# A change to a kernel

A Trainium2 kernel in Tile for eight cores. Each change is traced through the code before it is run; then its result is given, and at the end why.

## The inputs

From the reference program:

~~~python
D_MODEL = 1024
BATCH = 1
SEQ = 1024
DEPTH = 1
EPS = 1e-5
D_SSD = D_MODEL
SSD_HEAD_DIM = 64
SSD_HEADS = D_SSD // SSD_HEAD_DIM
SSD_GROUPS = 2
SSD_HEADS_PER_GROUP = SSD_HEADS // SSD_GROUPS
SSD_STATE = 128
CONV_WIDTH = 4
CHUNK = 128
D_XBC = D_SSD + 2 * SSD_GROUPS * SSD_STATE
D_ATTN = D_MODEL
ATTN_HEADS = 8
ATTN_QK_DIM = 64
ATTN_V_DIM = D_ATTN // ATTN_HEADS
D_QK = ATTN_HEADS * 2 * ATTN_QK_DIM
Q_BLOCK = 128
D_MIX = D_SSD + D_ATTN
SPLITS = [D_SSD,
          D_SSD + D_XBC,
          D_SSD + D_XBC + SSD_HEADS,
          D_SSD + D_XBC + SSD_HEADS + D_QK,
          D_SSD + D_XBC + SSD_HEADS + 2 * D_QK,
          D_SSD + D_XBC + SSD_HEADS + 2 * D_QK + D_ATTN]
D_IN_PROJ = SPLITS[-1] + D_ATTN
kernel_name = 'hybrid_ssd_diffattn_block'
_drawn_inputs = setup_float32
def setup_float32(seed: int = 0) -> dict:
    key = jax.random.key(0)
    ks = jax.random.split(key, 18)
    f32 = jnp.float32
    x = jax.random.normal(ks[0], (BATCH, SEQ, D_MODEL), f32)
    norm_gain = 1.0 + 0.02 * jax.random.normal(ks[1], (DEPTH, D_MODEL), f32)
    w_in = jax.random.normal(ks[2], (DEPTH, D_MODEL, D_IN_PROJ), f32) * D_MODEL ** -0.5
    conv_w = jax.random.normal(ks[3], (DEPTH, CONV_WIDTH, D_XBC), f32) * CONV_WIDTH ** -0.5
    conv_b = 0.02 * jax.random.normal(ks[4], (DEPTH, D_XBC), f32)
    u = jax.random.uniform(ks[5], (DEPTH, SSD_HEADS), f32)
    dt0 = jnp.exp(u * (math.log(0.1) - math.log(0.001)) + math.log(0.001))
    dt_bias = dt0 + jnp.log(-jnp.expm1(-dt0))
    a_log = jnp.log(jax.random.uniform(ks[6], (DEPTH, SSD_HEADS), f32, 1.0, 16.0))
    d_skip = 1.0 + 0.1 * jax.random.normal(ks[7], (DEPTH, SSD_HEADS), f32)
    ssd_norm_gain = 1.0 + 0.02 * jax.random.normal(ks[8], (DEPTH, D_SSD), f32)
    lambda_q1 = 0.1 * jax.random.normal(ks[9], (DEPTH, ATTN_QK_DIM), f32)
    lambda_k1 = 0.1 * jax.random.normal(ks[10], (DEPTH, ATTN_QK_DIM), f32)
    lambda_q2 = 0.1 * jax.random.normal(ks[11], (DEPTH, ATTN_QK_DIM), f32)
    lambda_k2 = 0.1 * jax.random.normal(ks[12], (DEPTH, ATTN_QK_DIM), f32)
    subln_gain = 1.0 + 0.02 * jax.random.normal(ks[13], (DEPTH, ATTN_V_DIM), f32)
    w_out = jax.random.normal(ks[14], (DEPTH, D_MIX, D_MODEL), f32) * D_MIX ** -0.5
    final_norm_gain = 1.0 + 0.02 * jax.random.normal(ks[15], (D_MODEL,), f32)
    return {'x': x, 'norm_gain': norm_gain, 'w_in': w_in, 'conv_w': conv_w,
            'conv_b': conv_b, 'dt_bias': dt_bias, 'a_log': a_log, 'd_skip': d_skip,
            'ssd_norm_gain': ssd_norm_gain, 'lambda_q1': lambda_q1,
            'lambda_k1': lambda_k1, 'lambda_q2': lambda_q2, 'lambda_k2': lambda_k2,
            'subln_gain': subln_gain, 'w_out': w_out, 'final_norm_gain': final_norm_gain}
def setup_float32(seed=0):
    import zlib
    import numpy as np
    out = dict(_drawn_inputs(seed))
    spreads = {}
    factors = {'conv_b': 3.783,
     'ssd_norm_gain': 21.381,
     'lambda_q1': 35.295,
     'lambda_k1': 51.372,
     'lambda_k2': 29.048,
     'subln_gain': 39.536,
     'final_norm_gain': 8.181,
     'lambda_q2': 8.0}
    for name, (base, spread) in spreads.items():
        noise = np.random.default_rng([zlib.crc32(name.encode()), seed]).standard_normal(out[name].shape)
        drawn = base * np.exp(spread * noise) if base else spread * noise
        out[name] = __import__('jax').numpy.asarray(drawn.astype(out[name].dtype))
    for name, factor in factors.items():
        out[name] = (out[name] * factor).astype(out[name].dtype)
    return out
def setup_inputs():
    return {k: jnp.asarray(v).astype(jnp.bfloat16) for k, v in setup_float32(0).items()}
~~~

## The kernel

This version passes the check below.

~~~python
import ml_dtypes
import numpy as np
import concourse.bass as bass
from concourse import mybir
F32 = mybir.dt.float32
BF16 = mybir.dt.bfloat16
ALU = mybir.AluOpType
ACTF = mybir.ActivationFunctionType
PE = mybir.EngineType.PE
DVE = mybir.EngineType.DVE
ACT = mybir.EngineType.Activation
POOL = mybir.EngineType.Pool
NOSYNC = mybir.DependencyInfo(mybir.DependencyClass.NoSync, mybir.DependencyReason.DATA)
SYNC = mybir.DependencyInfo(mybir.DependencyClass.Sync, mybir.DependencyReason.DATA)
SHARD8 = ("core_a", "core_b", "hbm")
EPS = 1e-5
LAMBDA_INIT = 0.2
P = 128
HALF = 512
NEG = -1.0e30
OSC = 2.0 ** -8
OMAX = 1.6e18
OOVF = 3.4028235e38 * OSC * OSC
def input_shard_spec():
    return {
        "dt_bias": (None, SHARD8),
        "a_log": (None, SHARD8),
        "d_skip": (None, SHARD8),
    }
ORDER = """
d d d d d d a0 a0 a0 a0 a2 a2 a0 d d d d a2 a2 a3 a3 d d d a3 a3 a1 a1 a0 a0 a2 d d a0 a0 a1 a1 d d
t a0 d d a3 d d a2 a2 s0 s0 s0 s0 a7 a7 a2 a2 a1 s0 s0 s0 s0 a5 a5 a0 d d a4 a4 d d a3 a3 a4 a4 a1
a1 a4 a4 a5 a5 a2 s0 s0 s0 s0 s0 a0 a0 d d a5 a5 a4 a1 a1 a6 a6 a1 a6 a6 d d a5 d d a3 a3 s0 s0 a1
a6 a6 a6 d d d d a4 a4 a4 a4 a3 s0 s0 a5 a5 a5 a5 s1 s1 s1 s1 a3 a4 a4 a1 a1 a2 a7 a7 p0 a4 d d s1
s1 s1 s1 a2 a2 s1 s1 s1 s1 s1 a4 a3 a3 a5 a5 o0 o0 o0 a7 a7 a5 a4 a4 s1 s1 a7 a6 a6 a6 a6 o0 o0 a5
f0 f0 s1 s1 a5 a5 f0 f0 p1 a7 a7 a7 a7 a7 a7 o1 o1 o1 a7 o1 o1 a6 a6 a6 a7 a6 f1 f1 o2 o2 o2 a6 a6
a7 a7 f1 f1 o2 o2 f2 f2 f2 f2
"""
def _tables():
    i = np.arange(P)
    ident = np.eye(P, dtype=np.float32)
    triu = (i[:, None] <= i[None, :]).astype(np.float32)
    pat64 = (i[:, None] % 64 == i[None, :] % 64).astype(np.float32) / 1024.0
    pat32 = (i[:, None] % 32 == i[None, :] % 32).astype(np.float32) / 1024.0
    small = np.concatenate([ident, triu], axis=1).astype(ml_dtypes.bfloat16)
    pats = np.concatenate([pat64, pat32], axis=1)
    bias = (8.0 * 2.0 ** -(np.arange(8) + 1.0)).astype(np.float32)[:, None]
    mask = np.ones((8, 6), np.float32)
    mask[0, 0:3] = 0.0
    return small, pats, bias, mask
def kernel(tc, ins, outs):
    nc = tc.nc
    out = outs[0]
    x, w_in, w_out = ins["x"], ins["w_in"], ins["w_out"]
    small_np, pats_np, bias_np, mask_np = _tables()
    small_t = nc.inline_tensor(small_np, name="tbl_small")
    pats_t = nc.inline_tensor(pats_np, name="tbl_pats")
    bias_t = nc.inline_tensor(bias_np, name="tbl_bias")
    mask_t = nc.inline_tensor(mask_np, name="tbl_mask")
    pid = nc.partition_id()
    from contextlib import ExitStack
    with ExitStack() as es:
        const = es.enter_context(tc.sbuf_pool(name="const", bufs=1))
        work = es.enter_context(tc.sbuf_pool(name="work", bufs=2))
        psA = es.enter_context(tc.psum_pool(name="psA", bufs=2))
        psD = es.enter_context(tc.psum_pool(name="psD", bufs=2))
        psS = es.enter_context(tc.psum_pool(name="psS", bufs=2))
        psW = es.enter_context(tc.psum_pool(name="psW", bufs=2))
        es.enter_context(tc.manual_schedule(engines={PE, DVE, ACT, POOL, mybir.EngineType.SP}))
        def act(out_, in_, func, **kw):
            return nc.scalar.activation(out_, in_, func, **kw)
        def gated(inst, after):
            tc.add_manual_dep(inst.ins, after.ins.name, SYNC, reason="bandwidth order")
            return inst
        def chain(prev, cur):
            return cur
        def bc(ap, shape):
            return ap.to_broadcast(shape)
        def silu_tanh(out_, z, t):
            nc.vector.scalar_tensor_tensor(out_, t, 1.0, z, ALU.add, ALU.mult)
        wsec = {}
        def wtile(name, n):
            t = const.tile([P, 8, n], BF16, name=f"w_{name}")
            wsec[name] = t
            return t
        def wload(eng, dst, off, k0=0, k1=8):
            return eng.dma_start(out=dst, in_=w_in[0, k0 * P:k1 * P, off].rearrange("(k p) n -> p k n", p=P))
        w_bc = wtile("bc", 512)
        w4 = const.tile([P, 4, 8, 128], BF16, name="w4")
        w_q, w_k, w_xs, w_zs = (w4[:, i, :, :] for i in range(4))
        wn = wtile("n", 258)
        kT = [const.tile([P, HALF], BF16, name=f"kT{i}") for i in range(2)]
        vN = [const.tile([P, 4, P], BF16, name=f"vN{i}") for i in range(2)]
        snd_bc = const.tile([P, 8, 2, 2, 64], BF16, name="snd_bc")
        rcv_bc = const.tile([P, 2, 2, 8, 64], BF16, name="rcv_bc")
        rcv_s = [const.tile([P, 8, 64], BF16, name=f"rcv_s{i}") for i in range(2)]
        snd_s = [const.tile([P, 8, 64], BF16, name=f"snd_s{i}") for i in range(2)]
        PIECES = [(0, 64), (512, 32), (768, 32)]
        snd_a = [const.tile([P, 8, n], BF16, name=f"snd_a{i}") for i, (_, n) in enumerate(PIECES)]
        rcv_a = [const.tile([P, 8, n], BF16, name=f"rcv_a{i}") for i, (_, n) in enumerate(PIECES)]
        snd_o = [const.tile([P, n * 8], BF16, name=f"snd_o{i}") for i, (_, n) in enumerate(PIECES)]
        rcv_o = [w_bc] + [w4[:, 2 * i:2 * i + 2, :, :].rearrange("p a k n -> p (a k n)").rearrange("p (r f) -> p r f", r=8) for i in range(2)]
        st = const.tile([P, 2, P], F32, name="st")
        stb = const.tile([P, 9, P], BF16, name="stb")
        xT = [const.tile([P, 8, 8, 64], BF16, name=f"xT{i}") for i in range(2)]
        xsR = [const.tile([P, 3 + HALF], BF16, name=f"xsR{i}") for i in range(2)]
        D = [dict() for _ in range(2)]
        shared = [t[:] for t in xT + [rcv_bc] + rcv_s + rcv_a + rcv_o[:1]] + rcv_o[1:]
        cc = es.enter_context(tc.collective(replica_groups=[list(range(8))], shared_outs=shared, sems=11))
        sem_i = [0]
        def exchange(dst, src, **kw):
            s = cc.sems[sem_i[0]]
            sem_i[0] += 1
            inc = cc.remote_dma_broadcast_einops(dst, src, remote_sem=s, **kw)
            return lambda: cc.wait_inc(s, inc, acquire=[dst])
        xo = const.tile([P, 1024], BF16, name="xo")
        xh = const.tile([P, 1024], BF16, name="xh")
        ngrow = const.tile([8, P], BF16, name="ngrow")
        grow = const.tile([9, P], BF16, name="grow")
        cwr = const.tile([4, 640], BF16, name="cwr")
        hmask = const.tile([P, 1], F32, name="hmask")
        small = const.tile([P, 256], BF16, name="small")
        patsT = const.tile([P, 256], F32, name="patsT")
        cb_row = const.tile([P, 5, 128], BF16, name="cb_row")
        conv_w, conv_b = ins["conv_w"], ins["conv_b"]
        ident, triu = small[:, 0:128], small[:, 128:256]
        ones = const.tile([P, 1], BF16, name="ones")
        mhalf = const.tile([P, 8], F32, name="mhalf")
        nc.vector.memset(mhalf[:], -0.5)
        warm = const.tile([P, 1], F32, name="warm")
        act(warm[:], mhalf[:, 0:1], ACTF.Tanh)
        nc.vector.memset(cb_row[:], 0.0)
        nc.vector.memset(ones[:], 1.0)
        nc.sync.dma_start(out=xo[0:64, :], in_=x[0, bass.ds(pid * 64, 64), :])
        nc.scalar.dma_start(out=xo[64:128, :], in_=x[0, bass.ds(pid * 64 + HALF, 64), :])
        nc.sync.dma_start(out=small[:], in_=small_t[:, :])
        nc.scalar.dma_start(out=ngrow[:], in_=ins["norm_gain"][0, :].rearrange("(k p) -> k p", p=P))
        nc.scalar.dma_start(out=cwr[:, 128:640], in_=conv_w[0, :, 1024:1536])
        nc.scalar.dma_start(out=cb_row[0:1, 1:5, :].rearrange("o b p -> o (b p)"), in_=conv_b[0:1, 1024:1536])
        nc.gpsimd.dma_start(out=xh[0:3, :], in_=x[0, bass.ds((pid * 64 + 1021) % 1024, 3), :])
        nc.gpsimd.dma_start(out=xh[3:6, :], in_=x[0, bass.ds(pid * 64 + 509, 3), :])
        nc.gpsimd.dma_start(out=hmask[0:6, :], in_=mask_t[bass.ds(pid, 1), :].rearrange("a p -> p a"))
        slope = const.tile([P, 1], F32, name="slope")
        nc.gpsimd.dma_start(out=slope[:], in_=bias_t[bass.ds(pid, 1), 0].partition_broadcast(P))
        nc.gpsimd.dma_start(out=cwr[:, 0:128], in_=conv_w[0, :, bass.ds(pid * 128, 128)])
        nc.gpsimd.dma_start(out=cb_row[0:1, 0, :], in_=conv_b[0:1, bass.ds(pid * 128, 128)])
        nc.gpsimd.dma_start(out=grow[0:8, :], in_=ins["ssd_norm_gain"][0, :].rearrange("(k p) -> k p", p=P))
        nc.gpsimd.dma_start(out=grow[8:9, :], in_=ins["subln_gain"][0:1, :])
        for k0 in (0, 4):
            wload(nc.sync, w_bc[:, k0:k0 + 4, :], slice(2048, 2560), k0, k0 + 4)
        wload(nc.sync, w_q, bass.ds(pid * 128 + 2576, 128))
        dtb = const.tile([P, 2], BF16, name="dtb")
        alog = const.tile([P, 2], BF16, name="alog")
        dsk = const.tile([P, 1], BF16, name="dsk")
        lamv = const.tile([P, 4, 64], BF16, name="lamv")
        nc.sync.dma_start(out=dtb[:], in_=ins["dt_bias"][0, :].partition_broadcast(P))
        nc.sync.dma_start(out=alog[:], in_=ins["a_log"][0, :].partition_broadcast(P))
        for h in range(2):
            nc.sync.dma_start(out=dsk[h * 64:(h + 1) * 64, :], in_=ins["d_skip"][0, h:h + 1].partition_broadcast(64))
        for i, nm in enumerate(("lambda_q1", "lambda_k1", "lambda_q2", "lambda_k2")):
            nc.sync.dma_start(out=lamv[:, i, :], in_=ins[nm][0, :].partition_broadcast(P))
        nc.gpsimd.memset(st[:, 0, :], 0.0)
        nc.gpsimd.memset(stb[:, 0, :], 0.0)
        nc.gpsimd.memset(xsR[0][:, 0:3], 0.0)
        pats = {64: patsT[:, 0:128], 32: patsT[:, 128:256]}
        cols = const.tile([P, 52], F32, name="cols")
        diag = const.tile([P, 5, 4, P], BF16, name="diag")
        def build_diag(blocks):
            for b in blocks:
                for t in range(4):
                    c = 32 + 4 * b + t
                    nc.vector.tensor_scalar(diag[:, b, t, :], ident, cols[:, c:c + 1], 0.5, ALU.mult, ALU.mult)
        dtbf = const.tile([P, 2], F32, name="dtbf")
        dskf = const.tile([P, 1], F32, name="dskf")
        aneg = const.tile([P, 2], F32, name="aneg")
        lprod = const.tile([P, 2, 64], F32, name="lprod")
        lsum = const.tile([P, 2], F32, name="lsum")
        lneg = const.tile([P, 1], F32, name="lneg")
        lexp = const.tile([P, 2], F32, name="lexp")
        sgh = const.tile([P, 8], F32, name="sgh")
        ag4 = const.tile([P, 1], F32, name="ag4")
        def small_consts():
            nc.vector.tensor_copy(dtbf[:], dtb[:])
            nc.vector.tensor_copy(dskf[:], dsk[:])
            act(aneg[:], alog[:], ACTF.Exp)
            nc.vector.tensor_scalar(aneg[:], aneg[:], -1.0, None, ALU.mult)
            for i in range(2):
                nc.vector.tensor_tensor_reduce(lprod[:, i, :], lamv[:, 2 * i, :], lamv[:, 2 * i + 1, :], 1.0, 0.0, ALU.mult, ALU.add, lsum[:, i:i + 1])
            act(lexp[:], lsum[:], ACTF.Exp)
            nc.vector.scalar_tensor_tensor(lneg[:], lexp[:, 1:2], -LAMBDA_INIT, lexp[:, 0:1], ALU.add, ALU.subtract)
            nc.vector.tensor_scalar(lneg[:], lneg[:], OSC, None, ALU.mult)
            nc.vector.tensor_scalar(sgh[:], cols[:, 8:16], 0.5, None, ALU.mult)
            nc.vector.tensor_scalar(ag4[:], cols[:, 16:17], 0.5 * (1.0 - LAMBDA_INIT), None, ALU.mult)
        wo = const.tile([P, 16, 1024], BF16, name="wo")
        ss = work.tile([P, 2], F32, name="ss")
        junk = wo[:, 0, :]
        act(junk[:, 0:512], xo[:, 0:512], ACTF.Square, accum_out=ss[:, 0:1])
        nc.vector.tensor_tensor_reduce(junk[:, 512:1024], xo[:, 512:1024], xo[:, 512:1024], 1.0, 1024 * EPS, ALU.mult, ALU.add, ss[:, 1:2])
        ms = work.tile([P, 1], F32, name="ms")
        nc.vector.tensor_scalar(ms[:], ss[:, 0:1], ss[:, 1:2], 1.0 / 1024, ALU.add, ALU.mult)
        rs = work.tile([P, 1], F32, name="rs")
        nc.gpsimd.tensor_tensor(rs[:], ms[:], mhalf[:, 0:1], ALU.pow)
        hss_ = work.tile([P, 1], F32, name="hss_")
        junk2 = wo[:, 1, :]
        act(junk2[0:6, :], xh[0:6, :], ACTF.Square, accum_out=hss_[0:6, :])
        nc.vector.tensor_scalar(xo[:], xo[:], rs[:], None, ALU.mult)
        hms = work.tile([P, 1], F32, name="ms")
        nc.vector.tensor_scalar(hms[0:6, :], hss_[0:6, :], 1.0 / 1024, EPS, ALU.mult, ALU.add)
        hrs = work.tile([P, 1], F32, name="rs")
        nc.gpsimd.tensor_tensor(hrs[0:6, :], hms[0:6, :], mhalf[0:6, 0:1], ALU.pow)
        prow = psD.tile([P, 8], BF16, name="pd")
        nc.tensor.transpose(prow[:], ngrow[:], ident[0:8, 0:8])
        nc.vector.tensor_copy(cols[:, 0:8], prow[:])
        xoT = const.tile([P, 8, 2, 67], BF16, name="xoT")
        pt = psA.tile([P, 8, 2, 64], BF16, name="ps")
        for k in range(8):
            nc.tensor.transpose(pt[:, k, :, :].rearrange("p h t -> p (h t)"), xo[:, k * P:(k + 1) * P], ident)
        ng_b = cols[:, 0:8].unsqueeze(2)
        gate0 = nc.vector.tensor_tensor(xoT[:, :, 0, 3:67], pt[:, :, 0, :], bc(ng_b, [P, 8, 64]), ALU.mult)
        wait_x0 = exchange(xT[0][:], xoT[:, :, 0, 3:67], repeat="R p k t -> S p k R t")
        nc.vector.tensor_scalar(xh[0:6, :], xh[0:6, :], hrs[0:6, :], hmask[0:6, :], ALU.mult, ALU.mult)
        nc.vector.tensor_tensor(xoT[:, :, 1, 3:67], pt[:, :, 1, :], bc(ng_b, [P, 8, 64]), ALU.mult)
        ph = psA.tile([P, 8, 2, 3], BF16, name="ps")
        for k in range(8):
            nc.tensor.transpose(ph[:, k, :, :].rearrange("p h t -> p (h t)"), xh[0:6, k * P:(k + 1) * P], ident[0:6, 0:6])
        for h in range(2):
            nc.vector.tensor_tensor(xoT[:, :, h, 0:3], ph[:, :, h, :], bc(ng_b, [P, 8, 3]), ALU.mult)
        biasT = const.tile([P, 1024], F32, name="biasT")
        nc.gpsimd.iota(biasT[:], [[1, 1024]], base=-896, channel_multiplier=-1, allow_small_or_imprecise_dtypes=True)
        nc.gpsimd.tensor_scalar(biasT[:], biasT[:], slope[:], 1.0, ALU.mult, ALU.mult)
        nc.gpsimd.affine_select(biasT[:], biasT[:], [[-1, 1024]], ALU.is_ge, NEG, base=896, channel_multiplier=1)
        gated(wload(nc.sync, w_k, bass.ds(pid * 128 + 3600, 128)), gate0)
        wload(nc.sync, wn[:, :, 0:128], bass.ds(pid * 128 + 4624, 128))
        wload(nc.sync, wn[:, :, 128:256], bass.ds(pid * 128 + 5648, 128))
        wload(nc.sync, wn[:, :, 256:258], bass.ds(pid * 2 + 2560, 2))
        wload(nc.sync, w_xs, bass.ds(pid * 128 + 1024, 128))
        wload(nc.sync, w_zs, bass.ds(pid * 128, 128))
        prow2 = psD.tile([P, 44], BF16, name="pd")
        for b in range(5):
            nc.tensor.transpose(prow2[:, 24 + 4 * b - 0:28 + 4 * b], cwr[:, b * P:(b + 1) * P], ident[0:4, 0:4])
        nc.tensor.transpose(prow2[:, 0:9], grow[:], ident[0:9, 0:9])
        nc.vector.tensor_copy(cols[:, 32:52], prow2[:, 24:44])
        nc.vector.tensor_copy(cols[:, 8:17], prow2[:, 0:9])
        build_diag((1, 2, 3, 4))
        nc.vector.tensor_scalar(cb_row[:], cb_row[:], 0.5, None, ALU.mult)
        raw = work.tile([P, 4, 2, 67], BF16, name="bcraw", bufs=1)
        for bp in range(2):
            pr = psA.tile([P, 2, 2, 67], F32, name="ps")
            prev = None
            for b in range(2):
                bb = 2 * bp + b
                for k in range(8):
                    prev = chain(prev, nc.tensor.matmul(pr[:, b, :, :], w_bc[:, k, bb * P:(bb + 1) * P], xoT[:, k, :, :], start=(k == 0), stop=(k == 7)))
            if bp == 0:
                act(raw[:, 0:2, :, :], pr[:], ACTF.Copy)
            else:
                nc.vector.tensor_copy(raw[:, 2:4, :, :], pr[:])
        pc = psA.tile([P, 4, 2, 64], F32, name="ps")
        prev = None
        for b in range(4):
            for t in range(4):
                prev = chain(prev, nc.tensor.matmul(pc[:, b, :, :], diag[:, 1 + b, t, :], raw[:, b, :, t:t + 64], start=(t == 0), stop=False))
            prev = chain(prev, nc.tensor.matmul(pc[:, b, :, :], cb_row[:, 1 + b, :], bc(ones[:], [P, 128]), start=False, stop=True))
        e = work.tile([P, 512], F32, name="xse")
        pcf = pc[:].rearrange("p b h t -> p (b h t)")
        act(e[:], pcf, ACTF.Tanh)
        sv = work.tile([P, 512], BF16, name="bcs", bufs=1)
        silu_tanh(sv[:], pcf, e[:])
        svv = sv[:].rearrange("p (b g n) -> p b g n", b=2, g=2)
        for g in range(2):
            nc.vector.tensor_copy(snd_bc[:, g * 4:(g + 1) * 4].rearrange("p s b h t -> p s b (h t)"), svv[:, :, g, :].unsqueeze(1).to_broadcast([P, 4, 2, 128]))
        wait_bc = exchange(rcv_bc[:], snd_bc[:], rearrange="R p S b h t -> S p b h R t")
        wait_x1 = exchange(xT[1][:], xoT[:, :, 1, 3:67], repeat="R p k t -> S p k R t")
        wait_x0()
        build_diag((0,))
        small_consts()
        xres = [const.tile([P, n * 8], BF16, name=f"xres{i}") for i, (_, n) in enumerate(PIECES)]
        gfs = {n: const.tile([P, n * 8], BF16, name=f"gf{n}") for n in (64, 32)}
        def late_loads():
            for q4 in range(4):
                gated(nc.sync.dma_start(out=wo[:, q4 * 4:(q4 + 1) * 4, :], in_=w_out[0, q4 * 512:(q4 + 1) * 512, :].rearrange("(r p) d -> p r d", p=P)), D[0]["v_done"])
            for (t0, n), t in zip(PIECES, xres):
                f = n * 8
                for j in range(P // n):
                    nc.sync.dma_start(out=t[j * n:(j + 1) * n, :], in_=x[0, bass.ds(pid * n + t0, n), j * f:(j + 1) * f])
            for n, t in gfs.items():
                f = n * 8
                for j in range(P // n):
                    nc.sync.dma_start(out=t[j * n:(j + 1) * n, :], in_=ins["final_norm_gain"][j * f:(j + 1) * f].partition_broadcast(n))
            nc.sync.dma_start(out=patsT[:], in_=pats_t[:, :])
        def proj_T(hf, w):
            pq = psA.tile([P, HALF], F32, name="ps")
            for k in range(8):
                nc.tensor.matmul(pq[:], w[:, k, :], xT[hf][:, k, :, :], start=(k == 0), stop=(k == 7))
            return pq
        def stage_proj(hf):
            d = D[hf]
            pq = proj_T(hf, w_q)
            yield
            d["qT"] = work.tile([P, HALF], BF16, name="qT")
            act(d["qT"][:], pq[:], ACTF.Copy)
            yield
            pk = proj_T(hf, w_k)
            yield
            act(kT[hf][:], pk[:], ACTF.Copy)
            yield
            d["sza"] = work.tile([P, 4, P], BF16, name="sza")
            n = 258 if hf == 0 else 256
            for b in range(4):
                pn = psA.tile([P, n], F32, name="ps")
                for k in range(8):
                    nc.tensor.matmul(pn[:], xT[hf][:, k, 2 * b:2 * b + 2, :].rearrange("p r t -> p (r t)"), wn[:, k, 0:n], start=(k == 0), stop=(k == 7))
                yield
                d["v_done"] = act(vN[hf][:, b, :], pn[:, 0:128], ACTF.Copy)
                e = work.tile([P, P], F32, name="zae")
                act(e[:], pn[:, 128:256], ACTF.Tanh, scale=0.5)
                silu_tanh(d["sza"][:, b, :], pn[:, 128:256], e[:])
                if hf == 0:
                    nc.vector.tensor_tensor(dtr[:, b, :], pn[:, 256:258], dtbf[:], ALU.add)
                yield
        dtr = const.tile([P, 8, 2], F32, name="dtr")
        def stage_dt():
            pn = psD.tile([P, 4, 2], F32, name="pd")
            prev = None
            for b in range(4):
                for k in range(8):
                    prev = chain(prev, nc.tensor.matmul(pn[:, b, :], xT[1][:, k, 2 * b:2 * b + 2, :].rearrange("p r t -> p (r t)"), wn[:, k, 256:258], start=(k == 0), stop=(k == 7)))
            nc.vector.tensor_tensor(dtr[:, 4:8, :], pn[:], dtbf[:].unsqueeze(1).to_broadcast([P, 4, 2]), ALU.add)
            ab = work.tile([P, 16], F32, name="ab", bufs=1)
            dtrf = dtr[:].rearrange("p c h -> p (c h)")
            nc.vector.scalar_tensor_tensor(ab[:], dtrf, -1.0, dtrf, ALU.mult, ALU.max)
            act(ab[:], ab[:], ACTF.Exp, scale=-1.0)
            act(ab[:], ab[:], ACTF.Ln, bias=1.0)
            dt = work.tile([P, 16], F32, name="dt", bufs=1)
            nc.vector.scalar_tensor_tensor(dt[:], dtrf, 0.0, ab[:], ALU.max, ALU.add)
            adt = work.tile([P, 8, 2], F32, name="adt", bufs=1)
            nc.vector.tensor_tensor(adt[:], dt[:].rearrange("p (c h) -> p c h", h=2), aneg[:].unsqueeze(1).to_broadcast([P, 8, 2]), ALU.mult)
            hi = work.tile([P, 16], BF16, name="adth", bufs=1)
            adtf = adt[:].rearrange("p c h -> p (c h)")
            nc.vector.tensor_copy(hi[:], adtf)
            lo = work.tile([P, 16], BF16, name="adtl", bufs=1)
            nc.vector.tensor_tensor(lo[:], adtf, hi[:], ALU.subtract)
            for hf in range(2):
                for nm, t in (("dt", dt), ("hi", hi), ("lo", lo)):
                    D[hf][nm] = t[:, hf * 8:(hf + 1) * 8]
        def stage_xz(hf):
            d = D[hf]
            px = proj_T(hf, w_xs)
            yield
            act(xsR[hf][:, 3:3 + HALF], px[:], ACTF.Copy)
            if hf == 0:
                nc.vector.tensor_copy(xsR[1][:, 0:3], xsR[0][:, HALF:HALF + 3])
            yield
            pz = proj_T(hf, w_zs)
            yield
            e2 = work.tile([P, HALF], F32, name="xse")
            act(e2[:], pz[:], ACTF.Tanh, scale=0.5)
            d["szs"] = work.tile([P, HALF], BF16, name="szs")
            silu_tanh(d["szs"][:], pz[:], e2[:])
            yield
            pc = psA.tile([P, HALF], F32, name="ps")
            for t in range(4):
                nc.tensor.matmul(pc[:], diag[:, 0, t, :], xsR[hf][:, t:t + HALF], start=(t == 0), stop=False)
            nc.tensor.matmul(pc[:], cb_row[:, 0, :], bc(ones[:], [P, HALF]), start=False, stop=True)
            yield
            e = work.tile([P, HALF], F32, name="xse")
            act(e[:], pc[:], ACTF.Tanh)
            d["xs"] = work.tile([P, HALF], BF16, name="xsS")
            silu_tanh(d["xs"][:], pc[:], e[:])
            yield
        def tok_view(t, hf):
            if hf == 0:
                return t[:].rearrange("p s t -> p (s t)")
            return t[:].rearrange("p s (q t) -> p q s t", q=2)
        def stage_ssd(hf):
            d = D[hf]
            BT = rcv_bc[:, 0, hf, :, :].rearrange("p r t -> p (r t)")
            CT = rcv_bc[:, 1, hf, :, :].rearrange("p r t -> p (r t)")
            pa = psD.tile([P, 8], F32, name="pd")
            nc.tensor.matmul(pa[:], triu, d["hi"], start=True, stop=False)
            nc.tensor.matmul(pa[:], triu, d["lo"], start=False, stop=True)
            acs = work.tile([P, 8], F32, name="acs")
            nc.vector.tensor_copy(acs[:], pa[:])
            L = work.tile([P, 2, 4, P], BF16, name="L", bufs=1)
            ecs = work.tile([P, 2, 4, P], BF16, name="ecs", bufs=1)
            fin = work.tile([P, 2, 4, 2], F32, name="fin")
            for h in range(2):
                pb = psD.tile([P, 4, P], F32, name="pd")
                seg = work.tile([P, 4, P], F32, name="seg", bufs=1)
                prev = None
                for c in range(4):
                    prev = chain(prev, nc.tensor.matmul(pb[:, c, :], bc(d["hi"][:, 2 * c + h:2 * c + h + 1], [P, P]), triu, start=True, stop=False))
                    prev = chain(prev, nc.tensor.matmul(pb[:, c, :], bc(d["lo"][:, 2 * c + h:2 * c + h + 1], [P, P]), triu, start=False, stop=True))
                yield
                nc.vector.tensor_copy(fin[:, 0, :, h], pb[:, :, P - 1])
                for c in range(4):
                    act(seg[:, c, :], pb[:, c, :], ACTF.Relu, scale=-1.0, bias=acs[:, 2 * c + h:2 * c + h + 1])
                yield
                act(L[:, h, :, :], seg[:], ACTF.Exp, scale=-1.0)
                act(ecs[:, h, :, :], pb[:], ACTF.Exp)
                yield
                nc.gpsimd.tensor_tensor(CTd_of(d)[:, h, :], CT, ecs[:, h, :, :].rearrange("p c l -> p (c l)"), ALU.mult)
                yield
            nc.vector.tensor_tensor(fin[:, 1, :, :], fin[:, 0, :, :], acs[:].rearrange("p (c h) -> p c h", h=2), ALU.subtract)
            fe = work.tile([P, 2, 4, 2], F32, name="fe")
            act(fe[:], fin[:], ACTF.Exp)
            pcb = psD.tile([P, 4, P], F32, name="pd")
            prev = None
            for c in range(4):
                sl = slice(c * P, (c + 1) * P)
                prev = chain(prev, nc.tensor.matmul(pcb[:, c, :], BT[:, sl], CT[:, sl], start=True, stop=True))
            yield
            cbm = work.tile([P, 4, P], BF16, name="cbm", bufs=1)
            nc.vector.tensor_tensor(cbm[:], pcb[:], triu.unsqueeze(1).to_broadcast([P, 4, P]), ALU.mult)
            M = work.tile([P, 2, 4, P], BF16, name="M", bufs=1)
            for h in range(2):
                nc.vector.tensor_tensor(M[:, h, :, :], L[:, h, :, :], cbm[:], ALU.mult)
            yield
            pxb = psD.tile([P, 8, P], BF16, name="pd")
            pxn = pxb[:, 0:4, :].rearrange("p c (h d) -> p (c h) d", h=2)
            pbn = pxb[:, 4:8, :]
            for c in range(4):
                sl = slice(c * P, (c + 1) * P)
                nc.tensor.transpose(pxn[:, 2 * c:2 * c + 2, :].rearrange("p h d -> p (h d)"), d["xs"][:, sl], ident)
            for c in range(4):
                sl = slice(c * P, (c + 1) * P)
                nc.tensor.transpose(pbn[:, c, :], BT[:, sl], ident)
            yield
            bn = work.tile([P, 4, P], BF16, name="bn", bufs=1)
            act(bn[:], pbn, ACTF.Copy)
            xdt = work.tile([P, 8, 64], BF16, name="xdt")
            nc.vector.tensor_tensor(xdt[:], pxn, d["dt"].unsqueeze(2).to_broadcast([P, 8, 64]), ALU.mult)
            yield
            xdd = work.tile([P, 8, 64], BF16, name="xdd", bufs=1)
            nc.gpsimd.tensor_tensor(xdd[:], xdt[:], fe[:, 1, :, :].rearrange("p c h -> p (c h)").unsqueeze(2).to_broadcast([P, 8, 64]), ALU.mult)
            yield
            pst = psD.tile([P, 4, P], F32, name="pd")
            prev = None
            for c in range(4):
                prev = chain(prev, nc.tensor.matmul(pst[:, c, :], bn[:, c, :], xdd[:, 2 * c:2 * c + 2, :].rearrange("p h d -> p (h d)"), start=True, stop=True))
            yield
            for c in range(4):
                g = hf * 4 + c
                for h in range(2):
                    hs = slice(h * 64, (h + 1) * 64)
                    nc.vector.scalar_tensor_tensor(st[:, (g + 1) % 2, hs], st[:, g % 2, hs], fe[:, 0, c, h:h + 1], pst[:, c, hs], ALU.mult, ALU.add)
                nc.gpsimd.tensor_copy(stb[:, g + 1, :], st[:, (g + 1) % 2, :])
            yield
            py = psD.tile([P, 4, P], F32, name="pd")
            prev = None
            for c in range(4):
                g = hf * 4 + c
                for h in range(2):
                    hs = slice(h * 64, (h + 1) * 64)
                    prev = chain(prev, nc.tensor.matmul(py[hs, c, :], xdt[:, 2 * c + h, :], M[:, h, c, :], start=True, stop=False))
                    prev = chain(prev, nc.tensor.matmul(py[hs, c, :], stb[:, g, hs], d["CTd"][:, h, c * P:(c + 1) * P], start=False, stop=True))
            yield
            t1 = work.tile([P, HALF], BF16, name="yt1", bufs=1)
            nc.vector.scalar_tensor_tensor(t1[:], d["xs"][:], dskf[:], py[:].rearrange("p c l -> p (c l)"), ALU.mult, ALU.add)
            if hf == 0:
                nc.vector.tensor_tensor(tok_view(snd_s[hf], hf), t1[:], d["szs"][:], ALU.mult)
            else:
                q = lambda a: a.rearrange("p (q s t) -> p q s t", q=2, s=8)
                nc.vector.tensor_tensor(tok_view(snd_s[hf], hf), q(t1[:]), q(d["szs"][:]), ALU.mult)
            d["wait_s"] = exchange(rcv_s[hf][:], snd_s[hf][:], rearrange="R p S t -> S p R t")
            yield
        def CTd_of(d):
            if "CTd" not in d:
                d["CTd"] = work.tile([P, 2, HALF], BF16, name="CTd", bufs=1)
            return d["CTd"]
        att_wait = {}
        def attn(i):
            hf, b = divmod(i, 4)
            d = D[hf]
            nk = (i + 1) * P
            sn = work.tile([P, 2, 1024], F32, name="sn", bufs=3)
            nmx = work.tile([P, 2, 2], F32, name="nmx", bufs=4)
            nch = (nk + 511) // 512
            for ch in range(nch):
                k0, k1 = ch * 512, min(nk, ch * 512 + 512)
                pss = []
                for m in range(2):
                    ms_ = slice(m * 64, (m + 1) * 64)
                    ps = psS.tile([P, 512], F32, name="S")
                    nc.tensor.matmul(ps[:, 0:k1 - k0], d["qT"][ms_, b * P:(b + 1) * P], kT[ch][ms_, 0:k1 - k0], start=True, stop=True)
                    pss.append(ps)
                yield
                for m in range(2):
                    init = 3.0e38 if ch == 0 else nmx[:, m, ch - 1:ch]
                    t0 = 896 - i * P + k0
                    nc.vector.tensor_tensor_reduce(sn[:, m, k0:k1], pss[m][:, 0:k1 - k0], biasT[:, t0:t0 + k1 - k0], -0.125, init, ALU.add, ALU.min, nmx[:, m, ch:ch + 1])
                yield
            E = work.tile([P, 2, 1024], BF16, name="E", bufs=3)
            rsum = work.tile([P, 2], F32, name="rsum", bufs=3)
            for m in range(2):
                act(E[:, m, 0:nk], sn[:, m, 0:nk], ACTF.Exp, scale=-1.0, bias=nmx[:, m, nch - 1:nch], accum_out=rsum[:, m:m + 1])
                yield
            rr = work.tile([P, 2], F32, name="rr", bufs=3)
            nc.vector.reciprocal(rr[:], rsum[:])
            dg = work.tile([P, 2, P], BF16, name="dg", bufs=3)
            nc.gpsimd.tensor_scalar(dg[:, 0, :], ident, rr[:, 0:1], OSC, ALU.mult, ALU.mult)
            nc.gpsimd.tensor_scalar(dg[:, 1, :], ident, rr[:, 1:2], lneg[:], ALU.mult, ALU.mult)
            yield
            wT = work.tile([P, 8, P], BF16, name="wT")
            for g0 in range(0, i + 1, 4):
                g1 = min(i + 1, g0 + 4)
                pw = psW.tile([P, 4, P], F32, name="pw")
                for j in range(g0, g1):
                    for m in range(2):
                        nc.tensor.matmul(pw[:, j - g0, :], E[:, m, j * P:(j + 1) * P], dg[:, m, :], start=(m == 0), stop=(m == 1))
                yield
                act(wT[:, g0:g1, :], pw[:, 0:g1 - g0, :], ACTF.Copy)
                yield
            po = psW.tile([P, P], F32, name="pw")
            for j in range(i + 1):
                nc.tensor.matmul(po[:], wT[:, j, :], vN[j // 4][:, j % 4, :], start=(j == 0), stop=(j == i))
            osq = work.tile([P, P], BF16, name="osq")
            oss = work.tile([P, 1], F32, name="oss", bufs=3)
            oc = work.tile([P, P], BF16, name="oc", bufs=3)
            yield
            nc.vector.tensor_scalar(oc[:], po[:], OMAX, -OMAX, ALU.min, ALU.max)
            act(osq[:], oc[:], ACTF.Square, accum_out=oss[:])
            yield
            om = work.tile([P, 1], F32, name="om")
            nc.vector.tensor_scalar(om[:], oss[:], 1.0 / 128, EPS * OSC * OSC, ALU.mult, ALU.add)
            orr = work.tile([P, 1], F32, name="orr")
            nc.gpsimd.tensor_tensor(orr[:], om[:], mhalf[:, 0:1], ALU.pow)
            yield
            om2 = work.tile([P, 1], F32, name="om2")
            nc.vector.scalar_tensor_tensor(om2[:], oss[:], OOVF, orr[:], ALU.is_le, ALU.mult)
            ya = work.tile([P, P], BF16, name="ya")
            nc.vector.scalar_tensor_tensor(ya[:], oc[:], om2[:], d["sza"][:, b, :], ALU.mult, ALU.mult)
            yield
            pt_ = psW.tile([P, P], BF16, name="pw")
            nc.tensor.transpose(pt_[:], ya[:], ident)
            yield
            pc_ = 0 if i < 4 else 1 + (i - 4) // 2
            n = PIECES[pc_][1]
            r = P // n
            o = (i % 4 if i < 4 else i % 2) * r
            nc.vector.tensor_scalar(snd_a[pc_][:, o:o + r, :].rearrange("p s t -> p (s t)"), pt_[:], ag4[:], None, ALU.mult)
            if o + r == 8:
                att_wait[pc_] = exchange(rcv_a[pc_][:], snd_a[pc_][:], rearrange="R p S t -> S p R t")
            yield
        def out_mm(ps_, act_ap, r0, cnt, wbase, n):
            f = n * 8
            for r in range(cnt):
                for j in range(P // n):
                    nc.tensor.matmul(ps_[j * n:(j + 1) * n, 0:f], act_ap[:, r0 + r, :], wo[:, wbase + r, j * f:(j + 1) * f], start=(r == 0), stop=(r == cnt - 1))
        accs = {}
        def prep_s(hf):
            d = D[hf]
            d["wait_s"]()
            t2 = work.tile([P, 8, 64], BF16, name="t2")
            nc.vector.tensor_tensor(t2[:], rcv_s[hf][:], rcv_s[hf][:], ALU.mult)
            rg = work.tile([P, 8, 64], BF16, name="rg")
            nc.gpsimd.tensor_tensor(rg[:], rcv_s[hf][:], bc(sgh[:].unsqueeze(2), [P, 8, 64]), ALU.mult)
            d["t2"], d["rg"] = t2, rg
        def stage_out_s(pi):
            t0, n = PIECES[pi]
            f = n * 8
            hf = 0 if pi == 0 else 1
            d = D[hf]
            ts = slice(0, 64) if pi == 0 else slice((pi - 1) * 32, pi * 32)
            pss = psA.tile([P, 2], F32, name="ps")
            prev = None
            for g in range(2):
                for r in range(4):
                    for j in range(P // n):
                        prev = chain(prev, nc.tensor.matmul(pss[j * n:(j + 1) * n, g:g + 1], d["t2"][:, g * 4 + r, ts], ones[:, 0:1], start=(r == 0), stop=(r == 3), skip_group_check=True))
            yield
            ms_ = work.tile([P, 2], F32, name="sms")
            nc.vector.tensor_scalar(ms_[:], pss[:], 0.25 / 512, EPS, ALU.mult, ALU.add)
            rs_ = work.tile([P, 2], F32, name="srs")
            nc.gpsimd.tensor_tensor(rs_[:], ms_[:], mhalf[:, 0:2], ALU.pow)
            prev_acc = xres[pi]
            for g in range(2):
                po = psA.tile([P, HALF], F32, name="ps")
                out_mm(po, d["rg"][:, :, ts], g * 4, 4, g * 4, n)
                yield
                acc = work.tile([P, HALF], F32, name=f"acc{g}", bufs=1 if g == 0 else 2)
                nc.vector.scalar_tensor_tensor(acc[:, 0:f], po[:, 0:f], rs_[:, g:g + 1], prev_acc[:, 0:f], ALU.mult, ALU.add)
                prev_acc = accs[pi] = acc
                yield
        def stage_out_a(pi):
            t0, n = PIECES[pi]
            f = n * 8
            att_wait[pi]()
            po = psA.tile([P, HALF], F32, name="ps")
            out_mm(po, rcv_a[pi], 0, 8, 8, n)
            yield
            h = work.tile([P, HALF], F32, name="xse")
            nc.vector.tensor_tensor(h[:, 0:f], po[:, 0:f], accs[pi][:, 0:f], ALU.add)
            hs_ = work.tile([P, HALF], BF16, name="hsq", bufs=1)
            hss = work.tile([P, 1], F32, name="hss")
            act(hs_[:, 0:f], h[:, 0:f], ACTF.Square, accum_out=hss[:])
            yield
            pm = psA.tile([P, 1], F32, name="ps")
            nc.tensor.matmul(pm[:], pats[n], hss[:], start=True, stop=True)
            yield
            hm = work.tile([P, 1], F32, name="hm")
            nc.vector.tensor_scalar(hm[:], pm[:], EPS, None, ALU.add)
            hr = work.tile([P, 1], F32, name="hr")
            nc.gpsimd.tensor_tensor(hr[:], hm[:], mhalf[:, 0:1], ALU.pow)
            nc.vector.scalar_tensor_tensor(snd_o[pi][:], h[:, 0:f], hr[:], gfs[n][:], ALU.mult, ALU.mult)
            exchange(rcv_o[pi] if pi else rcv_o[pi][:], snd_o[pi][:], repeat="R p f -> S p R f")()
            for j in range(P // n):
                eng = nc.sync if pi < 2 or j % 2 == 0 else nc.scalar
                eng.dma_start(out=out[0, t0:t0 + 8 * n, j * f:(j + 1) * f].rearrange("(r t) d -> t r d", t=n), in_=rcv_o[pi][j * n:(j + 1) * n, :, :])
            yield
        def stage_late():
            late_loads()
            wait_x1()
            wait_bc()
            yield
        def stage_dts():
            stage_dt()
            yield
        def stage_prep(hf):
            prep_s(hf)
            yield
        def dense():
            for hf in range(2):
                yield from stage_proj(hf)
                if hf == 0:
                    yield from stage_late()
                yield from stage_xz(hf)
        gens = {f"a{i}": attn(i) for i in range(8)}
        gens.update({f"s{i}": stage_ssd(i) for i in range(2)})
        gens.update({f"p{i}": stage_prep(i) for i in range(2)})
        gens.update({f"o{i}": stage_out_s(i) for i in range(3)})
        gens.update({f"f{i}": stage_out_a(i) for i in range(3)})
        gens.update({"d": dense(), "t": stage_dts()})
        for tok in ORDER.split():
            next(gens[tok])
        for tok, g in gens.items():
            assert next(g, None) is None and not list(g), tok
~~~

## The check

Each version is built for the chip and then run in the instruction-level simulator with its race detector on. The run must end, and the outputs must be finite and agree with the reference within bounds. A version can fail by a data race, a semaphore race, a deadlock, NaN or inf, wrong values, a read of memory that it has not written, or a refusal by the build. The simulator fills memory that was never written with NaN and refuses most reads of bytes that still belong to an earlier tile. Tile gives a tile its slot at its first write; tiles of one tag take their slots in the order in which the code first writes them, while other ready work may be reordered; a deadlock over slots is found when the kernel is built.

## Change 1, to the kernel above

~~~diff
--- before.py
+++ after.py
@@ -28,13 +28,13 @@
         "d_skip": (None, SHARD8),
     }
 ORDER = """
-d d d d d d a0 a0 a0 a0 a2 a2 a0 d d d d a2 a2 a3 a3 d d d a3 a3 a1 a1 a0 a0 a2 d d a0 a0 a1 a1 d d
-t a0 d d a3 d d a2 a2 s0 s0 s0 s0 a7 a7 a2 a2 a1 s0 s0 s0 s0 a5 a5 a0 d d a4 a4 d d a3 a3 a4 a4 a1
-a1 a4 a4 a5 a5 a2 s0 s0 s0 s0 s0 a0 a0 d d a5 a5 a4 a1 a1 a6 a6 a1 a6 a6 d d a5 d d a3 a3 s0 s0 a1
-a6 a6 a6 d d d d a4 a4 a4 a4 a3 s0 s0 a5 a5 a5 a5 s1 s1 s1 s1 a3 a4 a4 a1 a1 a2 a7 a7 p0 a4 d d s1
-s1 s1 s1 a2 a2 s1 s1 s1 s1 s1 a4 a3 a3 a5 a5 o0 o0 o0 a7 a7 a5 a4 a4 s1 s1 a7 a6 a6 a6 a6 o0 o0 a5
-f0 f0 s1 s1 a5 a5 f0 f0 p1 a7 a7 a7 a7 a7 a7 o1 o1 o1 a7 o1 o1 a6 a6 a6 a7 a6 f1 f1 o2 o2 o2 a6 a6
-a7 a7 f1 f1 o2 o2 f2 f2 f2 f2
+d d d d d a0 d a0 d a2 a2 d a0 a0 d a3 a3 d d a1 d t d d a0 d d a0 a2 d a1 d a2 d a3 s0 d s0 a3 d a1
+d a0 a3 a2 a1 a7 a0 s0 d a7 d s0 a4 a0 a3 s0 a4 d a3 a4 a2 s0 a2 a4 s0 a1 a3 a3 a5 d a5 a5 a0 s0 a4
+a5 a2 a4 a2 s1 a1 a6 a1 s0 a3 a0 a0 a4 a0 s0 d d d a5 a1 a4 a6 a2 s0 a4 s0 s0 d d a5 s1 a6 a1 d a6
+s1 s0 a5 a7 s0 a2 d a7 a1 d a6 s0 a5 s1 a4 d s1 a6 d a6 a4 a5 a5 s1 s0 a1 a4 d a5 a1 s1 a1 a4 p0 s1
+a4 s1 s1 a6 a2 s1 a2 o0 a3 o0 a3 s1 a6 a5 a3 a4 s1 a5 o0 a7 a5 o0 a4 s1 o0 a7 s1 a4 a6 f0 a6 a5 a7
+s1 a5 f0 a7 f0 a7 a6 s1 a5 f0 a7 a6 a7 p1 a6 o1 a7 o1 a6 o1 o1 o1 a6 a7 o2 a6 f1 a7 f1 a7 a7 o2 o2
+f1 a7 f1 o2 f2 o2 f2 f2 f2
 """
 def _tables():
     i = np.arange(P)
~~~

### Trace

1. The diff has one hunk, the body of the `ORDER` string. No tile, shape, tag, semaphore count or instruction is altered. What changes is the sequence in which the generators `d`, `t`, `a0`..`a7`, `s0`, `s1`, `p*`, `o*`, `f*` emit code. It therefore touches the program order of PE, ACT, DVE and Pool, the first-write order of the pool tags (`ps`, `pd`, `S`, `pw`, `sn`, `E`, `wT`, `L`, `CTd` and others), the order in which `exchange` takes `cc.sems`, and where each wait stands relative to the reads it protects.

2. Yields per generator. `stage_proj` gives 4 plus 2 for each of four `b`, so 12. `stage_late` gives 1 and `stage_xz` gives 6. `dense` is then 12+1+6+12+6 = 37: d13 is `stage_late`, d14..d19 are `stage_xz(0)`, d20..d31 are `stage_proj(1)`, d32..d37 are `stage_xz(1)`. `attn` has 13 yields for i<4 and 17 otherwise. `stage_ssd` has 17, `stage_out_s` 5, `stage_out_a` 4. Counting the new string gives d 37, s0 17, s1 17, a0..a3 13 each, a4..a7 17 each, o 5 each, f 4 each. No `next` is called past the end, and the closing assert holds.

3. Does s1 overlapping s0 break the one-slot tags? s1#1 follows s0#8, s1#2 follows s0#13, and s1#3 comes just before s0#14.
   - `seg`: s1 writes it at #2; s0 last reads it at #7.
   - `L`: s1 writes it at #3; s0's `M` reads it at #10.
   - `CTd`: s1 writes it at #4. s0's last read is the `py` matmul, `d["CTd"][:, h, c * P:(c + 1) * P]`, at s0#16, and the text has `s0 a5 s1` with those being s0#16, a5#8, s1#4.
   - `cbm`, `bn`, `xdd` and `yt1` come at s1#10 or later, after s0#17.
   
   Each earlier tile's last access precedes the next first write, so these slots cannot form a cycle.

4. `psD`, tag `pd`, two slots. At s1#1 the previous `pb` was finished at s0#7. `pa` is copied to `acs` at once, and s1's first `pb` stays live to s1#3. The other slot serves s0's `pcb` (#9 to #10) and `pxb` (#11 to #12). `pst` at s0#14 follows s1#3. `py` lives from s0#16 to #17, beside s1's second `pb` at s1#5. Never more than two are live.

5. Attention tags.
   - `sn`, three slots: a2, a3, a1 are live together at a1#2; later a7, a4, a5; then a7, a5, a6 at a6#2, after a4#6 has freed its tile. The maximum is three.
   - `E`, three slots: a2, a3, a1 at a1#3; a4, a5, a6 at a6#5. a7#5 comes after a4#10 and a5#10.
   - `wT`, two slots: a3 and a2; a4 and a5 at a5#9; a5 and a6 at a6#9, since a4#12 is earlier; a7#9 follows a5#12, leaving a6 and a7.
   
   These three tags fit.

6. Names and kT halves. a7#1 needs `d["qT"]` of half 1, set at d21, and stands after d22. a7#3 needs `kT[1]`, written at d23, and stands after d32. `att_wait[0]` is set at a3#13, before f0#1. `att_wait[1]` comes at a5#17 and `att_wait[2]` at a7#17, before f1#1 and f2#1. The final `accs[2]` is made at o2#5, before f2#2. `wait_s` is set at s0#17 before `p0`, and at s1#17 before `p1`. No KeyError arises.

7. Where does `t` stand against the waits? The first line up to it reads `d d d d d a0 d a0 d a2 a2 d a0 a0 d a3 a3 d d a1 d t`. Counting d gives 5, 6, 7, 8, 9, 10, 11, 12, then `t`. So `stage_dt` is emitted after d12, the end of `stage_proj(0)`, and before d13. In the old string `t` followed the seventeenth d.

8. What does `t` read? `nc.tensor.matmul(pn[:, b, :], xT[1][:, k, 2 * b:2 * b + 2, :]..., wn[:, k, 256:258], ...)`: b=0, k=0 reads ranks 0 and 1 of `xT[1]`; b=1, k=4 reads ranks 2 and 3; b=3, k=7 reads ranks 6 and 7. All eight cores' contributions are therefore read. Who writes them? `wait_x1 = exchange(xT[1][:], xoT[:, :, 1, 3:67], ...)`, a remote broadcast from every core.

9. Which line makes that read safe? Only `return lambda: cc.wait_inc(s, inc, acquire=[dst])`, called as `wait_x1()` inside `stage_late`, that is, in d13. Could another wait cover it? `wait_x0()` runs earlier, but on another semaphore and with `acquire` on `xT[0]`. `wait_bc()` is also in d13. Each exchange takes its own entry of `cc.sems`, so no earlier increment stands for x1. The Trainium skill's DMA page says that DMAs are not ordered by sharing a queue and that only the full completion increment shows that data has landed. Having issued x1 before `t` therefore orders nothing, least of all for seven other cores' writes.

10. Could dependency tracking repair this? The `acquire=[dst]` access comes later in program order than the matmuls, so at most it is placed after those reads. It cannot be moved ahead of them. The inner handling of the `cc` calls in `exchange` is not printed, but the code calls the acquiring wait separately for every other received buffer before the first read of the received data. The PE read of `xT[1]` is thus unordered with remote writes into the same SBUF bytes.

11. Is the other operand ready? `wn[:, :, 256:258]` has a local load that is tracked, and `dtbf` was written by `small_consts`. `dtr[:, 0:4, :]` is written at d6, d8, d10 and d12, so `t` sees all four blocks. Only `xT[1]` is exposed. `rcv_bc` is first read at s0#4, after d13, so it is covered.

12. Weighing. Slots, names and iterator counts close. The fault is `stage_dt` reading `xT[1]` ahead of `wait_x1()`, present on every schedule, since no path orders those remote writes before the reads. With timing in its favour the bytes may already have landed and the values may be right, but the race detector should report the unordered pair. If the data are late, the same fault would show as a read of unwritten memory or NaN, which ranks second. The forecast is a data race on `xT[1]`.

Verdict before the run: it fails with a data race (chance of passing: 4 in 100).

### Result

The version failed with a data race.

~~~text
concourse.bass_interp.WorkerRaceCondition: Worker process crashed during simulation: 1 (exit code 1), 2 (exit code 1), 3 (exit code 1), 4 (exit code 1), 5 (exit code 1), 6 (exit code 1), 7 (exit code 1), 8 (exit code 1)
Worker 1 raised bass_rust.RaceCondition: Multi-core race on xT1_146: prior op issued by core 0, current op issued by core 0 (detected on core 0)
READ(xT1_146) without proper synchronization with prior op WRITE(xT1_146) that updates collective_2_88 to 2, but this READ only waited on collective_2_88 >= 0.
Prior Instruction I-358 :  PL RemoteDMABroadcastHostgenTriggerAnt out=[dt.bfloat16@xT1_146_set:[[4096, 128], [1, 4096]]] in=[dt.bfloat16@xoT_230_set+70:[[1072, 128], [134, 8], [1, 64]]] contiguous_bytes=128 remote_sem=103 remote_sem_name=collective_2_88 local_sem_update=SyncUpdate(sync_type='semaphore', id=135, ant_name='DMAHOSTGEN3_88', update_mode='sem-add-imm', update_value=16, update_reg=None) src_stride_d=0 src_stride_i=262144 src_stride_j=268 dst_stride_s=128 dst_stride_i=262144 dst_stride_j=1024 dim_i=128 dim_j=8 dst_shared=False cce=0 cce_dtype=0 replica_group_size=8 port_peer_only=Fal [cut]
Current Instruction I-2186 :  PE Ldweights wait:S[DMAHOSTGEN3_88]>=16 in=[dt.bfloat16@xT1_146_set:[[4096, 128], [1, 128]]] tile_size=(128, 128) tile_position=(0, 0)  layer=timed_kernel
Prior Instruction Traceback:
File "kernel.py", line 273, in kernel
wait_x1 = exchange(xT[1][:], xoT[:, :, 1, 3:67], repeat="R p k t -> S p k R t")
File "kernel.py", line 114, in exchange
inc = cc.remote_dma_broadcast_einops(dst, src, remote_sem=s, **kw)
~~~

## Trying a fix

Steps 7 to 9 found this fault: I-2186 is the first PE load of `xT[1]` in `stage_dt`, and `collective_2_88` belongs to x1. It waited for `>= 0` because `wait_x1()` had declared nothing yet. The declaration must move ahead of `t`.

~~~diff
--- before.py
+++ after.py
@@ -611,8 +611,8 @@
         def stage_late():
             late_loads()
+            wait_bc()
+            yield
+        def stage_dts():
             wait_x1()
-            wait_bc()
-            yield
-        def stage_dts():
             stage_dt()
             yield
~~~

`wait_x1()` is still called once, now before the first matmul on `xT[1]`; `stage_proj(1)` and `stage_xz(1)` read later, from d20 on. The x1 send precedes `t` on every core and depends on none of its work, so no cycle arises. `rcv_bc` stays covered by d13. Recounting `pw`, `S` and `pd` gives at most two live tiles each. A hidden remote-ordering fault in the new `ORDER` is the remaining, smaller risk. Chance of passing: 90 in 100.

The patched version passed the check.

The pass confirms that `wait_x1()` ahead of `stage_dt` closes the race and that no second fault lay behind it in the simulator; the patched version was not run on a chip. The patch cures the fault with only the order that the read needs. `ORDER` stays as changed, nothing is given up, and `wait_bc()` may stay in `stage_late`, since d13 still precedes s0#4. The two edits are one move and were tested together.

## Why change 1 failed

The rule is a settled fact: by default `cc.wait_inc` executes nothing and holds no engine; of this core's accesses to the buffers in `acquire=[dst]`, it makes only the later ones wait for the count. A read emitted before the call is not held. In the passing kernel the place of `t` in `ORDER` alone gave that protection, because `stage_late` had already run.

On a chip this can do harm, not run: no wait for the arrivals stands between the eight cores' pushes and the matmul, and the DMA page says that only the full completion count shows landed data. Late data would give wrong dt values for the second half; early arrival would hide it.

The trace in hindsight. The forecast of the change was right, and steps 7 to 9 decided it. Step 1 overstates: it lists the order in which `exchange` takes `cc.sems`, and the first-write orders of `E`, `L` and `CTd`, among the things touched. Counted out, both strings take the generators' semaphores in one order (s0, a3, s1, a5, f0, a7, f1, f2) and first write those three tags in one order; the verdict does not rest on it.

Step 10 left the workings of `exchange` open and treated the acquire as an access that gets placed, though by default the call executes nothing. Step 12 says that slots close, but the trace had not counted `ps`, `S` and `pw`. The failing run did settle them, since it was built with the new `ORDER` and a deadlock over slots is found when the kernel is built. The unwritten-memory reading ranked second did not appear.

To carry over. When an emission order is permuted, check for each received buffer whether its acquiring wait is still emitted before the first read or write that must follow the arrival of the data, since `cc.wait_inc` protects only later accesses.
